# Moving the high half of one weight-panel split from GpSimd to the Scalar engine

A Trainium2 kernel in raw Bass, reviewed for correctness before it was run.

## The reference

~~~python
import math
import jax, jax.numpy as jnp
from jax import lax
import numpy as np
D_MODEL = 1024
BATCH = 1
SEQ = 1024
DEPTH = 1
HEAD_DIM = 64
NSA_HEADS = 4
NSA_KV_HEADS = 1
NSA_GROUP = NSA_HEADS // NSA_KV_HEADS
CMP_BLOCK = 32
CMP_STRIDE = 16
SEL_BLOCK = 32
SEL_TOPK = 4
WINDOW = 512
FORCE_SCORE = 1.0e4
S5_WIDTH = 256
S5_GROUP = 16
S5_GROUPS = S5_WIDTH // S5_GROUP
S5_STATE = 64
SB_HEADS = 4
D_FF = 2048
CONV_WIDTH = 3
Q_BLOCK = 128
NORM_EPS = 1e-6
NEG_INF = -1e30
N_BRANCHES = 3
NSA_Q = NSA_HEADS * HEAD_DIM
NSA_KV = NSA_KV_HEADS * HEAD_DIM
SB_WIDTH = SB_HEADS * HEAD_DIM
OFF_NSA_Q = 0
OFF_CMP = OFF_NSA_Q + NSA_Q
OFF_SEL = OFF_CMP + 2 * NSA_KV
OFF_WIN = OFF_SEL + 2 * NSA_KV
OFF_NSA_G = OFF_WIN + 2 * NSA_KV
OFF_S5 = OFF_NSA_G + NSA_HEADS * 3
OFF_SB = OFF_S5 + S5_WIDTH
OFF_MG = OFF_SB + 3 * SB_WIDTH
IN_COLS = OFF_MG + N_BRANCHES * D_MODEL
kernel_name = 'hybrid_nsa_s5_stickbreak_convffn'
def rms_norm(x, gain):
    xf = x.astype(jnp.float32)
    y = xf * lax.rsqrt(jnp.mean(xf * xf, axis=-1, keepdims=True) + NORM_EPS)
    return (y * gain.astype(jnp.float32)).astype(x.dtype)
def alibi_slopes(n):
    return jnp.asarray(2.0 ** (-8.0 * np.arange(1, n + 1) / n), dtype=jnp.float32)
def split_heads(a, n):
    return a.reshape(a.shape[0], a.shape[1], n, HEAD_DIM)
def nsa_mixer(q, kc, vc, ks, vs, kw, vw, gate_logits, q_gain, k_gain, cmp_pe, cmp_wk, cmp_wv):
    B, L = q.shape[0], q.shape[1]
    f32 = jnp.float32
    scale = HEAD_DIM ** -0.5
    q = rms_norm(q, q_gain).reshape(B, L, NSA_KV_HEADS, NSA_GROUP, HEAD_DIM)
    slopes = alibi_slopes(NSA_HEADS).reshape(NSA_KV_HEADS, NSA_GROUP)
    n_cmp = (L - CMP_BLOCK) // CMP_STRIDE + 1
    cmp_start = jnp.arange(n_cmp) * CMP_STRIDE
    cmp_idx = cmp_start[:, None] + jnp.arange(CMP_BLOCK)[None, :]
    pe = cmp_pe[:, None, :]
    k_blocks = kc[:, cmp_idx] + pe
    v_blocks = vc[:, cmp_idx] + pe
    k_cmp = rms_norm(jnp.einsum('bnlhd,hlde->bnhe', k_blocks, cmp_wk), k_gain[0])
    v_cmp = jnp.einsum('bnlhd,hlde->bnhe', v_blocks, cmp_wv)
    cmp_end = cmp_start + CMP_BLOCK - 1
    n_sel = L // SEL_BLOCK
    top_k = min(SEL_TOPK, n_sel)
    ks = rms_norm(ks, k_gain[1])
    ks_blk = ks.reshape(B, n_sel, SEL_BLOCK, NSA_KV_HEADS, HEAD_DIM).transpose(0, 3, 1, 2, 4)
    vs_blk = vs.reshape(B, n_sel, SEL_BLOCK, NSA_KV_HEADS, HEAD_DIM).transpose(0, 3, 1, 2, 4)
    sel_start = jnp.arange(n_sel) * SEL_BLOCK
    sel_ids = jnp.arange(n_sel)
    overlap = jnp.clip(jnp.minimum(cmp_start[:, None] + CMP_BLOCK, sel_start[None, :] + SEL_BLOCK)
                       - jnp.maximum(cmp_start[:, None], sel_start[None, :]), 0).astype(f32) / CMP_BLOCK
    kw = rms_norm(kw, k_gain[2])
    kw_pad = jnp.pad(kw, ((0, 0), (WINDOW, 0), (0, 0), (0, 0)))
    vw_pad = jnp.pad(vw, ((0, 0), (WINDOW, 0), (0, 0), (0, 0)))
    gates = jax.nn.sigmoid(gate_logits.astype(f32)).reshape(B, L, NSA_KV_HEADS, NSA_GROUP, 3)
    bi = jnp.arange(B)[:, None, None, None]
    hi = jnp.arange(NSA_KV_HEADS)[None, :, None, None]
    def block(n):
        t0 = n * Q_BLOCK
        qb = lax.dynamic_slice_in_dim(q, t0, Q_BLOCK, axis=1)
        t = t0 + jnp.arange(Q_BLOCK)
        s = jnp.einsum('bqhgd,bnhd->bhgqn', qb, k_cmp).astype(f32) * scale
        dist = t[:, None] - cmp_end[None, :]
        ok = dist >= 0
        s = jnp.where(ok, s - slopes[:, :, None, None] * dist.astype(f32), NEG_INF)
        p_cmp = jax.nn.softmax(s, axis=-1) * ok
        o_cmp = jnp.einsum('bhgqn,bnhd->bqhgd', p_cmp.astype(v_cmp.dtype), v_cmp)
        imp = jnp.einsum('bhgqn,ns->bhqs', p_cmp, overlap)
        cur = t // SEL_BLOCK
        ok_sel = sel_start[None, :] <= t[:, None]
        forced = (sel_ids[None, :] == 0) | (sel_ids[None, :] == cur[:, None])
        score = jnp.where(ok_sel, jnp.where(forced, FORCE_SCORE, imp), -1.0)
        _, idx = lax.top_k(score, top_k)
        k_sel = ks_blk[bi, hi, idx]
        v_sel = vs_blk[bi, hi, idx]
        pos = idx[..., None] * SEL_BLOCK + jnp.arange(SEL_BLOCK)
        dist = t[None, None, :, None, None] - pos
        ok = (dist >= 0)[:, :, None]
        s = jnp.einsum('bqhgd,bhqkld->bhgqkl', qb, k_sel).astype(f32) * scale
        s = jnp.where(ok, s - slopes[None, :, :, None, None, None] * dist[:, :, None].astype(f32), NEG_INF)
        p = jax.nn.softmax(s, axis=(-2, -1))
        o_sel = jnp.einsum('bhgqkl,bhqkld->bqhgd', p.astype(v_sel.dtype), v_sel)
        kb = lax.dynamic_slice_in_dim(kw_pad, t0, WINDOW + Q_BLOCK, axis=1)
        vb = lax.dynamic_slice_in_dim(vw_pad, t0, WINDOW + Q_BLOCK, axis=1)
        kpos = t0 - WINDOW + jnp.arange(WINDOW + Q_BLOCK)
        dist = t[:, None] - kpos[None, :]
        ok = (dist >= 0) & (dist < WINDOW) & (kpos[None, :] >= 0)
        s = jnp.einsum('bqhgd,bkhd->bhgqk', qb, kb).astype(f32) * scale
        s = jnp.where(ok, s - slopes[:, :, None, None] * dist.astype(f32), NEG_INF)
        p = jax.nn.softmax(s, axis=-1)
        o_win = jnp.einsum('bhgqk,bkhd->bqhgd', p.astype(vb.dtype), vb)
        g = lax.dynamic_slice_in_dim(gates, t0, Q_BLOCK, axis=1)
        o = g[..., 0:1] * o_cmp + g[..., 1:2] * o_sel + g[..., 2:3] * o_win
        return o.astype(q.dtype)
    out = lax.map(block, jnp.arange(L // Q_BLOCK))
    return jnp.moveaxis(out, 0, 1).reshape(B, L, NSA_Q)
def s5_mixer(u, a_re, a_im, log_dt, b_re, b_im, c_re, c_im, d_skip, w_glu):
    B, L = u.shape[0], u.shape[1]
    f32 = jnp.float32
    ug = u.astype(f32).reshape(B, L, S5_GROUPS, S5_GROUP)
    dt = jnp.exp(log_dt.astype(f32))[:, None]
    A = lax.complex(a_re.astype(f32), a_im.astype(f32))
    A_bar = jnp.exp(dt * A)
    B_c = lax.complex(b_re.astype(f32), b_im.astype(f32))
    B_bar = ((A_bar - 1.0) / A)[..., None] * B_c
    C_c = lax.complex(c_re.astype(f32), c_im.astype(f32))
    bu = jnp.einsum('blgc,gpc->blgp', ug.astype(B_bar.dtype), B_bar)
    def combine(e1, e2):
        a1, b1 = e1
        a2, b2 = e2
        return a1 * a2, a2 * b1 + b2
    a_seq = jnp.broadcast_to(A_bar, (1, L, S5_GROUPS, S5_STATE))
    _, states = lax.associative_scan(combine, (a_seq, bu), axis=1)
    y = jnp.real(jnp.einsum('blgp,gcp->blgc', states, C_c)) + d_skip.astype(f32) * ug
    y = jax.nn.gelu(y.reshape(B, L, S5_WIDTH)).astype(u.dtype)
    return y * jax.nn.sigmoid(y @ w_glu)
def stick_breaking_mixer(q, k, v):
    B, L = q.shape[0], q.shape[1]
    f32 = jnp.float32
    q = q * jnp.asarray(HEAD_DIM ** -0.5, q.dtype)
    upper = (jnp.arange(Q_BLOCK)[:, None] >= jnp.arange(Q_BLOCK)[None, :]).astype(f32)
    outs = []
    for n in range(L // Q_BLOCK):
        nk = n + 1
        t0 = n * Q_BLOCK
        qb = q[:, t0:t0 + Q_BLOCK]
        kp = k[:, :nk * Q_BLOCK]
        vp = v[:, :nk * Q_BLOCK]
        t = t0 + jnp.arange(Q_BLOCK)
        causal = jnp.arange(nk * Q_BLOCK)[None, :] < t[:, None]
        z = jnp.einsum('bqhd,bshd->bhqs', qb, kp).astype(f32)
        log_keep = jnp.where(causal, jax.nn.log_sigmoid(-z), 0.0)
        r_in = jnp.einsum('bhqmj,js->bhqms',
                          log_keep.reshape(B, SB_HEADS, Q_BLOCK, nk, Q_BLOCK), upper)
        tot = r_in[..., 0]
        later = lax.cumsum(tot, axis=3, reverse=True) - tot
        r = (r_in + later[..., None]).reshape(B, SB_HEADS, Q_BLOCK, nk * Q_BLOCK)
        weight = jnp.where(causal, jnp.exp(jnp.minimum(z + r, 0.0)), 0.0)
        outs.append(jnp.einsum('bhqs,bshd->bqhd', weight.astype(v.dtype), vp))
    return jnp.concatenate(outs, axis=1).reshape(B, L, SB_WIDTH)
def conv_ffn(h, w_up, conv_w, conv_b, w_down):
    u = h @ w_up
    c = u.shape[-1]
    u = lax.conv_general_dilated(u, conv_w[:, None, :].astype(u.dtype), window_strides=(1,),
                                 padding=[(CONV_WIDTH - 1, 0)], dimension_numbers=('NWC', 'WIO', 'NWC'),
                                 feature_group_count=c) + conv_b
    gate, val = jnp.split(u, 2, axis=-1)
    return (jax.nn.gelu(gate) * val) @ w_down
def setup_inputs(seed: int = 0) -> dict:
    key = jax.random.key(seed)
    ks = jax.random.split(key, 32)
    f32 = jnp.float32
    def nrm(k, shape, scale):
        return jax.random.normal(k, shape, f32) * scale
    hd = HEAD_DIM
    return {
        'x': nrm(ks[0], (BATCH, SEQ, D_MODEL), 1.0),
        'norm_mix': 1.0 + nrm(ks[1], (DEPTH, D_MODEL), 0.05),
        'w_in': nrm(ks[2], (DEPTH, D_MODEL, IN_COLS), D_MODEL ** -0.5),
        'nsa_q_gain': 1.0 + nrm(ks[3], (DEPTH, hd), 0.05),
        'nsa_k_gain': 1.0 + nrm(ks[4], (DEPTH, 3, hd), 0.05),
        'cmp_pe': nrm(ks[5], (DEPTH, CMP_BLOCK, hd), 0.1),
        'cmp_wk': nrm(ks[6], (DEPTH, NSA_KV_HEADS, CMP_BLOCK, hd, hd), (CMP_BLOCK * hd) ** -0.5),
        'cmp_wv': nrm(ks[7], (DEPTH, NSA_KV_HEADS, CMP_BLOCK, hd, hd), (CMP_BLOCK * hd) ** -0.5),
        's5_a_re': -0.5 + nrm(ks[8], (DEPTH, S5_GROUPS, S5_STATE), 0.01),
        's5_a_im': math.pi * jnp.arange(S5_STATE, dtype=f32) + nrm(ks[9], (DEPTH, S5_GROUPS, S5_STATE), 0.01),
        's5_log_dt': jax.random.uniform(ks[10], (DEPTH, S5_GROUPS), f32, math.log(1e-3), math.log(1e-1)),
        's5_b_re': nrm(ks[11], (DEPTH, S5_GROUPS, S5_STATE, S5_GROUP), (2 * S5_GROUP) ** -0.5),
        's5_b_im': nrm(ks[12], (DEPTH, S5_GROUPS, S5_STATE, S5_GROUP), (2 * S5_GROUP) ** -0.5),
        's5_c_re': nrm(ks[13], (DEPTH, S5_GROUPS, S5_GROUP, S5_STATE), S5_STATE ** -0.5),
        's5_c_im': nrm(ks[14], (DEPTH, S5_GROUPS, S5_GROUP, S5_STATE), S5_STATE ** -0.5),
        's5_d': nrm(ks[15], (DEPTH, S5_GROUPS, S5_GROUP), 1.0),
        's5_w_glu': nrm(ks[16], (DEPTH, S5_WIDTH, S5_WIDTH), S5_WIDTH ** -0.5),
        'w_br_nsa': nrm(ks[17], (DEPTH, NSA_Q, D_MODEL), NSA_Q ** -0.5),
        'w_br_s5': nrm(ks[18], (DEPTH, S5_WIDTH, D_MODEL), S5_WIDTH ** -0.5),
        'w_br_sb': nrm(ks[19], (DEPTH, SB_WIDTH, D_MODEL), SB_WIDTH ** -0.5),
        'w_out': nrm(ks[20], (DEPTH, D_MODEL, D_MODEL), D_MODEL ** -0.5),
        'norm_ffn': 1.0 + nrm(ks[21], (DEPTH, D_MODEL), 0.05),
        'w_up': nrm(ks[22], (DEPTH, D_MODEL, 2 * D_FF), D_MODEL ** -0.5),
        'conv_w': nrm(ks[23], (DEPTH, CONV_WIDTH, 2 * D_FF), CONV_WIDTH ** -0.5),
        'conv_b': nrm(ks[24], (DEPTH, 2 * D_FF), 0.02),
        'w_down': nrm(ks[25], (DEPTH, D_FF, D_MODEL), D_FF ** -0.5),
    }
def reference(x, norm_mix, w_in, nsa_q_gain, nsa_k_gain, cmp_pe, cmp_wk, cmp_wv,
              s5_a_re, s5_a_im, s5_log_dt, s5_b_re, s5_b_im, s5_c_re, s5_c_im, s5_d, s5_w_glu,
              w_br_nsa, w_br_s5, w_br_sb, w_out, norm_ffn, w_up, conv_w, conv_b, w_down):
    B, L, _ = x.shape
    for i in range(DEPTH):
        h = rms_norm(x, norm_mix[i])
        proj = h @ w_in[i]
        q_a = split_heads(proj[..., OFF_NSA_Q:OFF_NSA_Q + NSA_Q], NSA_HEADS)
        kc = split_heads(proj[..., OFF_CMP:OFF_CMP + NSA_KV], NSA_KV_HEADS)
        vc = split_heads(proj[..., OFF_CMP + NSA_KV:OFF_SEL], NSA_KV_HEADS)
        ks_ = split_heads(proj[..., OFF_SEL:OFF_SEL + NSA_KV], NSA_KV_HEADS)
        vs_ = split_heads(proj[..., OFF_SEL + NSA_KV:OFF_WIN], NSA_KV_HEADS)
        kw = split_heads(proj[..., OFF_WIN:OFF_WIN + NSA_KV], NSA_KV_HEADS)
        vw = split_heads(proj[..., OFF_WIN + NSA_KV:OFF_NSA_G], NSA_KV_HEADS)
        nsa_gates = proj[..., OFF_NSA_G:OFF_S5]
        u_s5 = proj[..., OFF_S5:OFF_SB]
        q_c = split_heads(proj[..., OFF_SB:OFF_SB + SB_WIDTH], SB_HEADS)
        k_c = split_heads(proj[..., OFF_SB + SB_WIDTH:OFF_SB + 2 * SB_WIDTH], SB_HEADS)
        v_c = split_heads(proj[..., OFF_SB + 2 * SB_WIDTH:OFF_MG], SB_HEADS)
        merge_g = jax.nn.sigmoid(proj[..., OFF_MG:].reshape(B, L, N_BRANCHES, D_MODEL))
        o_a = nsa_mixer(q_a, kc, vc, ks_, vs_, kw, vw, nsa_gates, nsa_q_gain[i], nsa_k_gain[i],
                        cmp_pe[i], cmp_wk[i], cmp_wv[i])
        o_b = s5_mixer(u_s5, s5_a_re[i], s5_a_im[i], s5_log_dt[i], s5_b_re[i], s5_b_im[i],
                       s5_c_re[i], s5_c_im[i], s5_d[i], s5_w_glu[i])
        o_c = stick_breaking_mixer(q_c, k_c, v_c)
        merged = (merge_g[:, :, 0] * (o_a @ w_br_nsa[i])
                  + merge_g[:, :, 1] * (o_b @ w_br_s5[i])
                  + merge_g[:, :, 2] * (o_c @ w_br_sb[i]))
        x = x + merged @ w_out[i]
        x = x + conv_ffn(rms_norm(x, norm_ffn[i]), w_up[i], conv_w[i], conv_b[i], w_down[i])
    return x
_drawn_inputs = setup_inputs
def setup_inputs(seed=0):
    import zlib
    import numpy as np
    out = dict(_drawn_inputs(seed))
    spreads = {}
    factors = {'nsa_q_gain': 6.822,
     'nsa_k_gain': 8.0,
     's5_a_re': 64.0,
     's5_a_im': 26.36,
     's5_log_dt': 26.888,
     's5_b_re': 36.832,
     's5_b_im': 37.144,
     's5_c_re': 37.144,
     's5_c_im': 37.256,
     'conv_b': 3.85}
    for name, (base, spread) in spreads.items():
        noise = np.random.default_rng([zlib.crc32(name.encode()), seed]).standard_normal(out[name].shape)
        drawn = base * np.exp(spread * noise) if base else spread * noise
        out[name] = __import__('jax').numpy.asarray(drawn.astype(out[name].dtype))
    for name, factor in factors.items():
        out[name] = (out[name] * factor).astype(out[name].dtype)
    return out
~~~

## The kernel before

This version passed the check below.

Parts that the change does not touch are left out, as marked.

~~~python
from contextlib import ExitStack
import concourse.bass as bass
from concourse import mybir
F32 = mybir.dt.float32
F32R = mybir.dt.float32r
BF16 = mybir.dt.bfloat16
I32 = mybir.dt.int32
ALU = mybir.AluOpType
ACT = mybir.ActivationFunctionType
AX = mybir.AxisListType
P = 128
D = 1024
L = 1024
KC = D // P
TB = L // P
HALF = 512
HD = 64
NH = 4
N_CMP = (L - 32) // 16 + 1
N_SEL = L // 32
TOPK = 4
FF = 2048
S5_CHUNK = 8
EPS = 1e-6
NEG = -1e30
FORCE = 1e4
SLOPES = [2.0 ** (-8.0 * (h + 1) / NH) for h in range(NH)]
SCALE = HD ** -0.5
GELU = ACT.Gelu_apprx_tanh
TWO_PI = 6.283185307179586
PI_A = 6.28125
PI_B = 0.0019350051879882812
PI_C = 3.0199159819567e-07
MAGIC = 12582912.0
OFF_Q, OFF_CMP, OFF_SEL, OFF_G, OFF_S5 = 0, 256, 384, 640, 652
OFF_SB, OFF_MG = 908, 1676
PANELS = [("col", OFF_S5), ("col", OFF_S5 + P)]
PANELS += [("col", OFF_SB + P * i) for i in range(4)]
PANELS += [("row", (OFF_SB + 512, 0)), ("row", (OFF_SB + 512, 1))]
P_S5MERGE = len(PANELS)
PANELS += [("merge", (1, j)) for j in range(4)]
P_NSAPROJ = len(PANELS)
PANELS += [("col", OFF_CMP), ("row", (OFF_Q, 0)), ("row", (OFF_Q, 1)),
           ("kvg", (OFF_SEL, 0)), ("kvg", (OFF_SEL, 1))]
PANELS += [("merge", (1, j)) for j in range(4, 8)]
P_SBMERGE = len(PANELS)
PANELS += [("merge", (2, j)) for j in range(8)]
P_NSAMERGE = len(PANELS)
PANELS += [("merge", (0, j)) for j in range(8)]
P_OUT = len(PANELS)
PANELS += [("out", (g, i)) for g in range(2) for i in range(4)]
NP = len(PANELS)
SLOT = 1280
SWAP = NP % 2
NKV = 268
KV_ORDER = (4, 5, 6, 7, 0, 1, 2, 3)
def merge_panel(q):
    if q < 8:
        return P_S5MERGE + q if q < 4 else P_NSAPROJ + 5 + q - 4
    return (P_SBMERGE if q < 16 else P_NSAMERGE) + q % 8
def program(nc, x, norm_mix, w_in, nsa_q_gain, nsa_k_gain, cmp_pe, cmp_wk, cmp_wv,
            s5_a_re, s5_a_im, s5_log_dt, s5_b_re, s5_b_im, s5_c_re, s5_c_im, s5_d, s5_w_glu,
            w_br_nsa, w_br_s5, w_br_sb, w_out, norm_ffn, w_up, conv_w, conv_b, w_down, out, x2_dram):
    ctx = ExitStack()
    with ctx:
        def sb(name, shape, dt=F32, at=ctx):
            return at.enter_context(nc.sbuf_tensor(name, shape, dt))
        def sem(name):
            return ctx.enter_context(nc.semaphore(name))
        ps = ctx.enter_context(nc.psum_tensor("ps", [P, 8, HALF], F32))
        hTh = sb("hTh", [P, KC, L], F32R)
        hTl = sb("hTl", [P, KC, L], F32R)
        raw = sb("raw", [P, 2, SLOT])
        wh = sb("wh", [P, 2, SLOT], F32R)
        wl = sb("wl", [P, 2, SLOT], F32R)
        zero1 = sb("zero1", [P, 1])
        ident = sb("ident", [P, P])
        ident16 = sb("ident16", [P, P], BF16)
        strict_mask = sb("strict_mask", [P, P], BF16)
        diag_mask = sb("diag_mask", [P, P], BF16)
        edge_mask = sb("edge_mask", [P, P], BF16)
        cmp_mask = sb("cmp_mask", [P, TB, N_CMP], BF16)
        cmp_ok = sb("cmp_ok", [P, N_CMP])
        sel_m = sb("sel_m", [P, TB, N_SEL], BF16)
# ... lines 85 to 167 left out
        UNITS = [(h2, q) for h2 in (0, 2) for q in range(2)]
        STEPS = []
# ... lines 170 to 173 left out
        NS = len(STEPS)
        NJ = NS // 2
        UNIT_END = {j: STEPS[2 * j][0] for j in range(NJ) if j == NJ - 1 or STEPS[2 * j + 2][0] != STEPS[2 * j][0]}
        TWO_BANKS = 26
        W_SLOT = [c % 4 for c in range(NS)]
        T_BANK = [2 if c < TWO_BANKS else 2 + c % 2 for c in range(NS)]
        OUT_BANK = [3, 3, 7, 7]
# ... lines 181 to 186 left out
        SB_FILLS = [(q, k) for q in range(4) for k in (0, 1, 2, 3, 8, 4, 5, 6, 7, 9)]
# ... lines 188 to 202 left out
        NB = NH * N_CMP
# ... lines 204 to 232 left out
        def n_prod(kind, arg):
# ... lines 234 to 241 left out
            return 8 if arg[1] == 3 else 1
        def n_elem(kind):
            return {"col": 1024, "row": 1024, "kvg": 4 * NKV, "merge": 1280, "out": 1024}[kind]
        prod_after, n = [], 0
# ... lines 246 to 254 left out
        lag_dram = nc.dram_tensor("lag_keep", (16, 16, S5_CHUNK, 16), F32, kind="Internal").ap()
# ... lines 256 to 258 left out
        ROWS, PIECES = [], []
# ... lines 260 to 266 left out
        NPC = len(PIECES)
        ROW_END = {end: row for row, (n, br, h, end) in enumerate(ROWS)}
        PARTNER = {(ROWS[row][:3], kb): i for i, (row, kb, nb, off) in enumerate(PIECES)}
        PV_OPS = [i for i, (row, *rest) in enumerate(PIECES) if ROWS[row][2] % 2]
        PV_EVEN = {i: PARTNER[ROWS[PIECES[i][0]][:2] + (ROWS[PIECES[i][0]][2] - 1,), PIECES[i][1]] for i in PV_OPS}
        PV_COUNT = {}
        for count, i in enumerate(PV_OPS):
            PV_COUNT[i] = PV_COUNT[PV_EVEN[i]] = count + 1
        N_END = {end: n for n, br, h, end in ROWS if h == NH - 1 and br == "sel"}
        FILLS = 100
        fills = [("fill", k) for k in range(FILLS)]
        ONE_GATE_BANK = (0, 1, 2, 3, 8, 4, 5, 6, 7, 9)
# ... lines 279 to 285 left out
        PLAN = fills[0:4] + [("q", n) for n in range(TB)] + fills[4:14] + [("cs", 0), ("cs", 1), ("half", 0)] + fills[14:22]
# ... lines 287 to 292 left out
        LAG_EXP, LAG_SCALE, LAG_T, LAG_PV, LAG_OUT = 1, 2, 5, 6, 7
# ... lines 294 to 317 left out
        def _(eng):
# ... lines 319 to 337 left out
            def load_s5():
                s5col = lambda a: a[0].rearrange("(i g) p -> (g p) i", g=2)
                dt_v = s5_log_dt[0].rearrange("(i g o) -> g i o", g=2, o=1)
                for g in range(2):
                    load(sm(2)[64 * g:64 * g + 64].rearrange("p (i o) -> p i o", o=1),
                         dt_v[g:g + 1].broadcast_to((64, 8, 1)), "s5_in")
                load(sm(0), s5col(s5_a_re), "s5_in")
                load(sm(1), s5col(s5_a_im), "s5_in")
# ... lines 346 to 348 left out
                for ri, c in enumerate((s5_c_re, s5_c_im)):
                    load(craw[ri].rearrange("p (m s) -> p m s", m=2), c[0].rearrange("(m a) c s -> (a c) m s", m=2), "s5_in")
            for p, (kind, arg) in enumerate(PANELS):
                if p >= 2:
                    eng.wait_ge(S("w_split"), p - 1)
                dst = raw[:, p % 2, :]
                landing = S(f"w_in{p % 2}")
                if kind == "col":
                    eng.dma_start(dst[:, 0:1024].rearrange("p (k n) -> p k n", k=KC),
                                  w_in[0, :, arg:arg + P].rearrange("(k p) n -> p k n", p=P)).then_inc(landing, 16)
                elif kind == "row":
                    c0, i = arg
                    eng.dma_start(dst[:, 0:1024].rearrange("p (k n) -> p k n", k=4),
                                  w_in[0, i * 512:(i + 1) * 512, c0:c0 + 256].rearrange("(k p) n -> p k n", p=P)
                                  ).then_inc(landing, 16)
                elif kind == "kvg":
                    c0, i = arg
                    eng.dma_start(dst[:, 0:4 * NKV].rearrange("p (k n) -> p k n", k=4),
                                  w_in[0, i * 512:(i + 1) * 512, c0:c0 + NKV].rearrange("(k p) n -> p k n", p=P)
                                  ).then_inc(landing, 16)
                elif kind == "merge":
                    b, j = arg
                    c0 = OFF_MG + b * D + j * P
                    eng.dma_start(dst[:, 0:1024].rearrange("p (k n) -> p k n", k=KC),
                                  w_in[0, :, c0:c0 + P].rearrange("(k p) n -> p k n", p=P)).then_inc(landing, 16)
                    eng.dma_start(dst[:, 1024:1280].rearrange("p (k n) -> p k n", k=2),
                                  w_mix[b][0, :, j * P:(j + 1) * P].rearrange("(k p) n -> p k n", p=P)
# ... lines 376 to 413 left out
            def load_up(j, k):
                eng.dma_start(raw[:, k ^ SWAP, 0:1024].rearrange("p (k n) -> p k n", k=KC),
                              w_up[0, :, bass.ds(j * P + k * FF, P)].rearrange("(k p) n -> p k n", p=P)
                              ).then_inc(S(f"up_in{k}"), 16)
            for k in range(2):
                eng.wait_ge(S("w_split"), NP - 1 + k)
                load_up(0, k)
            eng.wait_ge(S("x2_part"), 16)
# ... lines 422 to 428 left out
            for d in range(16):
# ... lines 430 to 432 left out
                else:
                    eng.wait_ge(S("dn_split"), d - 1)
                eng.dma_start(raw[:, (d % 2) ^ SWAP, 0:1024].rearrange("p (k n) -> p k n", k=2),
                              w_down[0, i * 256:(i + 1) * 256, g * HALF:(g + 1) * HALF]
                              .rearrange("(k p) n -> p k n", p=P)).then_inc(S(f"dn_in{d % 2}"), 16)
                if d == 3:
                    eng.wait_ge(S("act_done"), 16)
                    eng.wait_ge(S("dn_used"), 1)
                    eng.wait_ge(S("x2_saved"), 32)
                    for r in range(2):
                        eng.dma_start(res[r], x2_dram[:, r * HALF:(r + 1) * HALF]
                                      .rearrange("(t p) d -> p t d", p=P)).then_inc(S("res_in"), 16)
            for g in range(2):
                for q in range(4):
                    eng.wait_ge(S("y_added"), 8 * g + 2 * q + 2)
                    eng.dma_start(out[0, q * 256:(q + 1) * 256, g * HALF:(g + 1) * HALF]
                                  .rearrange("(t p) d -> p t d", p=P), res[g][:, 2 * q:2 * q + 2, :]
                                  ).then_inc(S("stored"), 16)
            eng.wait_ge(S("stored"), 128)
        @block.gpsimd
        def _(eng):
            seq = [0]
            def then(ins):
                seq[0] += 1
                ins.then_inc(S("pool_seq"), 1)
                eng.wait_ge(S("pool_seq"), seq[0])
            def select(out_, pattern, op, fill, base, mult):
                then(eng.affine_select(out=out_, in_=out_, pattern=pattern, compare_op=op, fill=fill,
                                       base=base, channel_multiplier=mult))
            then(eng.memset(ident[:, :], 0.0))
            select(ident[:, :], [[-1, P]], ALU.not_equal, 1.0, 0, 1)
            then(eng.memset(zero1[:, :], 0.0))
            eng.tensor_copy(ident16[:, :], ident[:, :]).then_inc(S("ident_ready"), 1)
            then(eng.memset(row_even, 1.0))
            select(row_even, [[-32, 4]], ALU.is_ge, 0.0, 0, 1)
            eng.affine_select(out=row_even, in_=row_even, pattern=[[32, 4]], compare_op=ALU.is_ge, fill=0.0,
                              base=15, channel_multiplier=-1).then_inc(S("row_even"), 1)
            def split(p, n, s_in, v_in, s_hi, s_lo):
                eng.wait_ge(s_in, v_in)
                eng.tensor_tensor(wh[:, p, 0:n], raw[:, p, 0:n], zero1[:, 0:1].broadcast_to((P, n)),
                                  ALU.add).then_inc(s_hi[0], 1)
                eng.wait_ge(*s_hi)
                eng.tensor_tensor(wl[:, p, 0:n], raw[:, p, 0:n], wh[:, p, 0:n].bitcast(F32),
                                  ALU.subtract).then_inc(s_lo, 1)
            def split_panel(p):
                if p >= 2:
                    eng.wait_ge(S("prod"), prod_after[p - 2] + (p == 2))
                split(p % 2, n_elem(PANELS[p][0]), S(f"w_in{p % 2}"), landed[p], (S("w_hi"), p + 1), S("w_split"))
            split_panel(0)
            split_panel(1)
            then(eng.memset(strict_mask[:, :], 0.0))
            select(strict_mask[:, :], [[-1, P]], ALU.is_gt, NEG, 0, 1)
            then(eng.memset(diag_mask[:, :], 0.0))
            select(diag_mask[:, :], [[-1, P]], ALU.is_ge, NEG, 0, 1)
            then(eng.memset(edge_mask[:, :], 0.0))
            select(edge_mask[:, :], [[1, P]], ALU.is_gt, NEG, 0, -1)
            then(eng.memset(cmp_mask[:, :, :], 0.0))
            select(cmp_mask[:, :, :], [[P, TB], [-16, N_CMP]], ALU.is_ge, NEG, -31, 1)
            then(eng.memset(cmp_ok[:, :], 1.0))
            select(cmp_ok[:, :], [[-16, N_CMP]], ALU.is_ge, 0.0, -31, 1)
            then(eng.memset(sel_m[:, :, :], 1.0))
            select(sel_m[:, :, :], [[P, TB], [-32, N_SEL]], ALU.is_ge, 0.0, -32, 1)
            then(eng.memset(sel_m[:, :, 0:1], 0.0))
            then(eng.memset(sel_a[:, :, :], 0.0))
            select(sel_a[:, :, :], [[P, TB], [-32, N_SEL]], ALU.is_ge, FORCE, -32, 1)
            select(sel_a[:, :, :], [[P, TB], [-32, N_SEL]], ALU.is_ge, -1.0, 0, 1)
            eng.memset(sel_a[:, :, 0:1], FORCE).then_inc(S("consts"), 1)
            split_panel(2)
            eng.wait_ge(S("n1xn"), TB)
            eng.memset(s5w[:, 4096:6144], 0.0).then_inc(S("toep_zero"), 1)
            for p in range(3, P_NSAPROJ + 9):
                split_panel(p)
            eng.wait_ge(S("normed"), 1)
            eng.wait_ge(S("w_split"), P_NSAPROJ + 9)
            then(eng.memset(kselT[64:P, :], 0.0))
            then(eng.memset(kwinT[64:96, :], 0.0))
            then(eng.iota(kselT[64:65, :], pattern=[[1, L]], base=0, channel_multiplier=0,
                          allow_small_or_imprecise_dtypes=True))
            then(eng.iota(kwinT[64:65, :], pattern=[[1, L]], base=0, channel_multiplier=0,
# ... lines 512 to 524 left out
            for h in range(NH):
                then(eng.memset(qT[64:65, :, h, :], SLOPES[h]))
            eng.memset(zero1[:, :], 0.0).then_inc(S("nsa_consts"), 1)
            eng.wait_ge(S("nsa_consts"), 1)
            for p in range(P_NSAPROJ + 9, NP):
                split_panel(p)
            for k in range(2):
                eng.wait_ge(S("prod"), prod_after[NP - 2 + k])
                split(k ^ SWAP, 1024, S(f"up_in{k}"), 16, (S("up_hi"), k + 1), S("up_split"))
            with eng.Fori(1, 16) as j:
                for k in range(2):
                    eng.wait_ge(S("up_done"), 2 * j + (k - 1))
                    split(k ^ SWAP, 1024, S(f"up_in{k}"), 16 * j + 16, (S("up_hi"), 2 * j + (k + 1)), S("up_split"))
            for d in range(16):
                if d < 2:
                    eng.wait_ge(S("up_done"), 31 + d)
                else:
                    dn_consumed(eng, d - 2)
                split((d % 2) ^ SWAP, 1024, S(f"dn_in{d % 2}"), 16 * (d // 2 + 1), (S("dn_hi"), d + 1), S("dn_split"))
        @block.tensor
        def _(eng):
# ... lines 546 to 564 left out
            def panel_ready(p):
                eng.wait_ge(S("w_split"), p + 1)
            def col_half(p, hf, bank, part=None, low=None):
                s = p % 2
                for kc in range(KC) if part is None else (2 * part, 2 * part + 1):
                    w = slice(kc * P, (kc + 1) * P)
                    t = slice(hf * HALF, (hf + 1) * HALF)
                    if low is not None:
                        eng.wait_ge(S("n1lo"), low + kc + 1)
                    ins = mm3(ps[:, bank, :], wh[:, s, w], wl[:, s, w], hTh[:, kc, t], hTl[:, kc, t],
                              kc == 0, kc == KC - 1)
                if part in (None, 3):
                    ins.then_inc(S("prod"), 1)
            def row_panels(p, bank_free):
                for i in range(2):
                    panel_ready(p + i)
                    s = (p + i) % 2
                    for b in range(4):
                        if i == 0:
                            bank_free(b)
                        for r in range(2):
                            tb = 2 * b + r
                            for k in range(4):
# ... lines 588 to 590 left out
                                ins = mm3(ps[:, b, r * 256:(r + 1) * 256], hTh[:, kc, t], hTl[:, kc, t],
                                          wh[:, s, w], wl[:, s, w], kc == 0 and r == 0, kc == KC - 1)
                        if i == 1:
                            ins.then_inc(S("prod"), 1)
                    if i == 0:
                        ins.then_inc(S("prod"), 1)
            def merge_piece(q, piece):
                p = merge_panel(q)
# ... lines 599 to 611 left out
            def branch_half(q, hf):
# ... lines 613 to 627 left out
                for k in range(2):
                    w = slice(1024 + k * P, 1024 + (k + 1) * P)
                    t = slice(hf * HALF, (hf + 1) * HALF)
                    ins = mm3(ps[:, 6 if q < 4 else b0 + 2 + hf, :], wh[:, s, w], wl[:, s, w], br_h[:, k, t], br_l[:, k, t],
                              k == 0, k == 1)
                ins.then_inc(S("prod"), 1)
            def c_transposes():
                eng.wait_ge(S("cpack_ready"), 1)
# ... lines 636 to 834 left out
            for i in range(2):
                panel_ready(p + 3 + i)
                s = (p + 3 + i) % 2
                for tb in KV_ORDER:
# ... lines 839 to 850 left out
                    if i == 1:
                        ins.then_inc(S("prod"), 1)
                if i == 0:
                    ins.then_inc(S("prod"), 1)
            eng.wait_ge(S("kv_read"), 1)
            for q in range(4, 6):
# ... lines 857 to 876 left out
            def fill(k):
# ... lines 878 to 899 left out
                for k in range(2):
                    w = slice(1024 + k * P, 1024 + (k + 1) * P)
                    t = slice(hf * HALF, (hf + 1) * HALF)
                    ins = mm3(ps[:, 2 if q >= 8 else 2 + hf, :], wh[:, p % 2, w], wl[:, p % 2, w], br_h[:, k, t], br_l[:, k, t],
                              k == 0, k == 1)
                ins.then_inc(S("prod"), 1)
            def x_free(i):
                if i < 2:
# ... lines 908 to 1017 left out
            for g in range(2):
                for i in range(4):
# ... lines 1020 to 1022 left out
                    for tb in (4, 5, 6, 7, 0, 1, 2, 3) if g == 0 and i == 0 else range(TB):
# ... lines 1024 to 1033 left out
                        for k in range(2):
# ... lines 1035 to 1038 left out
                            ah, al = (first_h[:, kc, t], first_l[:, kc, t]) if kc < 3 else (hTh[:, kc, t], hTl[:, kc, t])
                            ins = mm3(ps[:, tb, :], ah, al, wh[:, s, w], wl[:, s, w], kc == 0, kc == KC - 1)
                        if i == 3:
                            ins.then_inc(S("prod"), 1)
                    if i < 3:
                        ins.then_inc(S("prod"), 1)
            def up_half(jj, u, k, hf, low=None):
                for kc in range(KC):
                    if low is not None:
                        eng.wait_ge(S("n2lo"), low + kc + 1)
                    w = slice(kc * P, (kc + 1) * P)
                    t = slice(hf * HALF, (hf + 1) * HALF)
                    ins = mm3(ps[:, 4 * u + 2 * k + hf, :], wh[:, k ^ SWAP, w], wl[:, k ^ SWAP, w],
                              hTh[:, kc, t], hTl[:, kc, t], kc == 0, kc == KC - 1)
                if hf:
# ... lines 1054 to 1074 left out
            for d in range(16):
                g, i = d // 8, d % 8
                eng.wait_ge(S("dn_split"), d + 1)
                for tb in range(TB):
# ... lines 1079 to 1083 left out
                    for k in range(2):
# ... lines 1085 to 1089 left out
                        ah, al = (early_h[:, cg, t], early_l[:, cg, t]) if cg < 2 else (hTh[:, cg % 8, t], hTl[:, cg % 8, t])
                        ins = mm3(ps[:, tb, :], ah, al, wh[:, (d % 2) ^ SWAP, w], wl[:, (d % 2) ^ SWAP, w], cg % 16 == 0, cg % 16 == 15)
                    if i == 7:
                        ins.then_inc(S("y_ready"), 1)
# ... lines 1094 to 1096 left out
        def _(eng):
# ... lines 1098 to 1103 left out
                for tb in range(t0, t1 + 1):
                    if tb < t1:
                        source_ready(tb)
                        if tb >= 6:
                            eng.wait_ge(S(tag + "ps"), 8)
                        eng.activation(xn[tb % 6], merged[:, tb, :], ACT.Square,
                                       accum_out=rowss[:, 0, tb:tb + 1]).then_inc(S(tag + "ss"), 1)
                    if tb > t0:
                        eng.wait_ge(S(tag + "ms"), tb)
                        eng.activation(rowss[:, 1, tb - 1:tb], rowss[:, 1, tb - 1:tb], ACT.Sqrt
                                       ).then_inc(S(tag + "rt"), 1)
            def norm_high(tag, gain, hf):
                for g in range(hf * KC, hf * KC + KC):
                    c = g % KC
                    eng.wait_ge(S(tag + "ps"), g + 1)
                    eng.activation(hTh[:, c, hf * HALF:(hf + 1) * HALF], ps[:, n_bank(g), :], ACT.Copy,
                                   scale=gain[:, c:c + 1]).then_inc(S(tag + "hi"), 1)
            x_ready = lambda tb: eng.wait_ge(S(f"x_in{tb}"), 16)
            norm_tiles("n1", x_ready, 0, 4)
            eng.wait_ge(S("gain_in"), 16)
            norm_high("n1", gain1, 0)
            norm_tiles("n1", x_ready, 4, TB)
            norm_high("n1", gain1, 1)
            def evac(m):
                t = slice(m % 2 * HALF, (m % 2 + 1) * HALF)
                if m < 4:
                    dst = uT[:, m // 2, t]
                elif m < 12:
                    dst = (qS if m < 8 else kS)[:, m // 2 % 2, t]
                else:
                    dst = vS[:, 2 * (m - 12):2 * (m - 12) + 2, :].rearrange("p a b -> p (a b)")
                eng.wait_ge(S("prod"), [1, 3, 2, 4][m] if m < 4 else m + 1 if m < 12 else prod_before(7) + m - 11)
                eng.activation(dst, ps[:, m % 4, :], ACT.Copy, scale=SCALE if 4 <= m < 8 else 1.0).then_inc(S("main_free"), 1)
            eng.wait_ge(S("s5_in"), 16 * 9)
            eng.activation(sm(4), sm(2), ACT.Exp).then_inc(S("s5_dt"), 1)
            evac(0)
            evac(2)
            evac(1)
            eng.wait_ge(S("s5_angles"), 1)
            eng.activation(sm(14), sm(5), ACT.Tanh, scale=0.5).then_inc(S("s5_tanh"), 1)
            eng.activation(sm(12), sm(8), ACT.Sin)
            eng.activation(sm(13), sm(9), ACT.Sin).then_inc(S("s5_sin"), 1)
            evac(3)
            evac(4)
            evac(5)
            for b in range(4):
                eng.wait_ge(S("uc_ps"), b + 1)
                eng.activation(u_chunk[:, :, 2 * b:2 * b + 2, :].rearrange("p g s c -> p s g c"),
                               ps[:, 4 + b, :].rearrange("p (s g c) -> p s g c", s=2, g=16), ACT.Copy
                               ).then_inc(S("uc_read"), 1)
            evac(6)
            evac(7)
            for b in range(4):
                eng.wait_ge(S("ug_ps"), b + 1)
                eng.activation(u_grp[:, 4 * b:4 * b + 4, :].rearrange("p g j -> p (g j)"), ps[:, 4 + b, :], ACT.Copy
                               ).then_inc(S("ug_read"), 1)
            evac(8)
            evac(9)
            eng.wait_ge(S("lag_ps"), 1)
            eng.activation(g_lag, ps[:, 0, 0:256], ACT.Copy).then_inc(S("lag_read"), 1)
            for b in range(4):
                eng.wait_ge(S("wst_ps"), b + 1)
                eng.activation(w_in_st[:, b // 2, b % 2 * 4:b % 2 * 4 + 4, :].rearrange("p i n -> p (i n)"),
                               ps[:, 4 + b, :], ACT.Copy).then_inc(S("wst_read"), 1)
            for m in range(10, 16):
                evac(m)
            def merge_gate(q, hf):
                p = merge_panel(q)
                th = th_s5 if q < 7 else th_nsa
                eng.wait_ge(S("prod"), prod_before(p) + gate_prod(q, hf))
                if 1 <= q <= 8:
                    eng.wait_ge(S("br_read"), 2 * (q - 1) + hf + 1)
# ... lines 1176 to 1188 left out
            def sb_wT(c):
                eng.wait_ge(S("wT_ps"), c + 1)
                if c >= 2:
                    eng.wait_ge(S("pv_done"), c // 2)
                eng.activation(wT[c % 2][:, c_left(c):HALF], ps[:, T_BANK[c], c_left(c):HALF], ACT.Copy
                               ).then_inc(S("wT_read"), 1)
            eng.wait_ge(S("x_ready"), 2)
# ... lines 1196 to 1204 left out
                        sb_wT(2 * j - 2 + e)
                if j == S5_Y + 2:
                    for m in range(2):
                        eng.wait_ge(S("y_read"), 2 * m + 2)
                        eng.activation(mixT[:, m, :], mixT[:, m, :], GELU).then_inc(S("yg_ready"), 1)
                if j == S5_GLU + 1:
                    for k in range(4):
                        eng.wait_ge(S("glu_ps"), k + 1)
                        eng.activation(gl[k], ps[:, 4 + k, :], ACT.Sigmoid).then_inc(S("glu_sig"), 1)
            eng.wait_ge(S("qk_ms"), 1)
            eng.activation(small[:, 48:96], small[:, 0:48], ACT.Sqrt).then_inc(S("qk_rt"), 1)
            eng.wait_ge(S("kv_read"), 2)
            eng.activation(gates[:, :, :].rearrange("p a b -> p (a b)"), gates[:, :, :].rearrange("p a b -> p (a b)"),
                           ACT.Sigmoid).then_inc(S("gates_ready"), 1)
            for q in range(4, 6):
                for hf in range(2):
                    merge_gate(q, hf)
            eng.wait_ge(S("kc_ms"), 1)
            eng.activation(small[0:N_CMP, 162:163], small[0:N_CMP, 161:162], ACT.Sqrt).then_inc(S("kc_rt"), 1)
            for op in PLAN:
                kind, n = op[0], op[1]
                if kind == "fill" and fill_piece(n)[1] in (3, 7):
                    merge_gate(fill_piece(n)[0], fill_piece(n)[1] // 4)
                elif kind == "q" and n % 2:
                    eng.wait_ge(S("q_ps"), n + 1)
                    eng.wait_ge(S("cmp_done"), 2)
                    eng.activation(qT[0:HD, n, :, :].rearrange("p h q -> p (h q)"), ps[0:HD, 4 + n % 4, :], ACT.Copy
                                   ).then_inc(S("q_odd"), 1)
                elif kind == "split":
                    eng.wait_ge(S("prod"), prod_after[merge_panel(7)])
                    eng.wait_ge(S("o_read"), 4)
                    for k in range(2):
                        eng.activation(br_h[:, k, :], mixT[:, k, :], ACT.Copy).then_inc(S("mix_hi"), 1)
                elif kind == "half":
                    eng.wait_ge(S("pc_sub"), n + 1)
                    flat = arena2[:, 0:4 * NB]
                    eng.activation(flat, flat, ACT.Exp).then_inc(S("pc_exp"), 1)
                elif kind == "pc":
                    eng.wait_ge(S("pc_fill"), n + 1)
                    if n >= 2:
                        eng.wait_ge(S("pvc_done"), n - 1)
                    i = n + n // 4
                    eng.activation(pcT[n % 2][0:N_CMP, :], ps[0:N_CMP, 4 + i % 2, :], ACT.Copy
                                   ).then_inc(S("pcT_read"), 1)
                elif kind == "exp":
                    end = ROWS[n][3]
                    eng.wait_ge(S("max_ready"), n + 1)
                    if end >= 4:
                        eng.wait_ge(S("pT_ps"), end - 3)
                    else:
                        eng.wait_ge(S("pvc_done"), TB)
                        eng.wait_ge(S("mk_fill"), 2)
                    for i in range(NPC):
                        row, kb, nb, off = PIECES[i]
                        d = 2 * (n % 4) + off // 4
                        if row == n:
                            eng.activation(prow(i, nb), ps[:, 4 + i % 3, 0:nb * P], ACT.Exp,
                                           bias=neg_max[:, n % 8:n % 8 + 1], accum_out=den[:, d:d + 1]
                                           ).then_inc(S("p_exp"), 1)
                elif kind == "tp":
                    eng.wait_ge(S("pT_ps"), n + 1)
                    if n >= 4:
                        eng.wait_ge(S("pv_nsa"), PV_COUNT[n - 4])
                    nb = PIECES[n][2]
                    src = ps[:, 1, 0:nb * P]
                    if n % 4 >= 2:
                        src = src.rearrange("p (t d) -> p t d", d=HD)
                    eng.activation(pT_slot(n % 4, nb), src, ACT.Copy).then_inc(S("pT_read"), 1)
            def mixed_high(j):
                eng.wait_ge(S("merge_done"), 16 + 2 * j + 2)
                dst = first_h[:, j, :] if j < 3 else hTh[:, j, :]
                eng.activation(dst, merged[:, j, :], ACT.Copy, scale=0.5).then_inc(S("mT_hi"), 1)
            for q in range(16, 24):
                for hf in range(2):
                    merge_gate(q, hf)
                if 17 <= q < 20:
                    mixed_high(q - 17)
            eng.wait_ge(S("prod"), prod_after[P_OUT - 1])
            for j in range(3, KC):
                mixed_high(j)
# ... lines 1285 to 1308 left out
            for cg in range(2):
                eng.wait_ge(S("act_done"), 14)
                eng.activation(early_h[:, cg, :], act[:, cg, :], ACT.Copy).then_inc(S("dn_hi_x"), 1)
            for u in range(2):
                ffn_pair(7, u, False)
            for cg in range(2, 32):
# ... lines 1315 to 1319 left out
                if cg == 8:
                    eng.wait_ge(S("act_done"), 16)
                eng.activation(hTh[:, cg % 8, :], act[:, cg % 16, :], ACT.Copy).then_inc(S("dn_hi_x"), 1)
        @block.vector
        def _(eng):
# ... lines 1325 to 1330 left out
            def over(ap, shape):
                return ap.broadcast_to(shape)
            def norm_tiles(tag, t0, t1, before=lambda tb: None):
                for tb in range(t0, t1 + 1):
                    if tb < t1:
# ... lines 1336 to 1339 left out
                    if tb > t0:
                        t = tb - 1
                        eng.wait_ge(S(tag + "rt"), t + 1)
                        then(eng.reciprocal(rowss[:, 2, t:t + 1], rowss[:, 1, t:t + 1]))
                        ts(xn[t % 6], merged[:, t, :], rowss[:, 2, t:t + 1], None, ALU.mult
                           ).then_inc(S(tag + "xn"), 1)
            def norm_low(tag, gain, hf):
# ... lines 1347 to 1367 left out
            ts(row_mask[:, 1:2], row_mask[:, 0:1], -1.0, 1.0, ALU.mult, ALU.add)
            then(ts(sm(7), sm(7), MAGIC, None, ALU.subtract))
            for part in (PI_A, PI_B, PI_C):
                then(stt(sm(6), sm(7), -part, sm(6), ALU.mult, ALU.add))
            then(ts(sm(8), sm(6), 0.5, None, ALU.mult))
            then(ts(sm(10), sm(8), -1.0, None, ALU.mult))
            then(tt(sm(10), sm(10), sm(8), ALU.min))
            ts(sm(9), sm(10), TWO_PI / 4, None, ALU.add).then_inc(S("s5_angles"), 1)
            eng.wait_ge(S("s5_sin"), 1)
            eng.wait_ge(S("s5_tanh"), 1)
# ... lines 1378 to 1415 left out
            def evac(m, value):
                eng.wait_ge(S("prod"), value)
                hf = m % 2
                t = slice(hf * HALF, (hf + 1) * HALF)
# ... lines 1420 to 1471 left out
            eng.tensor_copy(cT[0], ps[:, 0, 0:256]).then_inc(S("cT_read"), 1)
            ts(cT[1], ps[:, 0, 256:512], -1.0, None, ALU.mult).then_inc(S("cT_read"), 1)
            powers(e_pow, p_rev, b_bar, (ALU.subtract, ALU.add)).then_inc(S("e_ready"), 1)
            eng.wait_ge(S("cT_read"), 2)
# ... lines 1476 to 1548 left out
            def merge(q, halves=(0, 1)):
                p = merge_panel(q)
                th = th_s5 if q < 7 else th_nsa
                for hf in halves:
                    t = slice(hf * HALF, (hf + 1) * HALF)
                    bank = 6 if q < 4 else 2 if 8 <= q < 16 else 6 + hf if q < 6 else 2 + hf
                    eng.wait_ge(S("th_done"), 2 * q + hf + 1)
                    eng.wait_ge(S("prod"), prod_before(p) + branch_prod(q, hf))
                    dst = merged[:, q % 8, t] if q < 8 else th[:, t]
                    stt(dst, th[:, t], 1.0, ps[:, bank, :], ALU.add, ALU.mult).then_inc(S("br_read"), 1)
# ... lines 1559 to 1621 left out
            for i, tb in enumerate(KV_ORDER):
                eng.wait_ge(S("prod"), prod_before(P_NSAPROJ + 4) + i + 1)
                eng.tensor_copy(kv_tok[:, tb, :], ps[:, tb, 0:256])
                if i % 4 == 3:
# ... lines 1626 to 1667 left out
            def compressed(hb):
# ... lines 1669 to 1708 left out
                then(ts(imp, repl[:, :, 0:32], -9.0, -1.0, ALU.is_equal, ALU.add))
                ts(mbias, imp, -NEG, None, ALU.mult).then_inc(S("mask_ready"), 1)
            def row_max(i):
                row, kb, nb, off = PIECES[i]
# ... lines 1713 to 1724 left out
            def scale_row(row):
# ... lines 1726 to 1735 left out
                p = prow(first, PIECES[end][3] + PIECES[end][2])
                ts(p, p, c, None, ALU.mult).then_inc(S("p_scaled"), 1)
            for op in PLAN:
                kind, n = op[0], op[1]
# ... lines 1740 to 1772 left out
            eng.wait_ge(S("on_read"), TB)
            eng.wait_ge(S("prod"), prod_after[P_SBMERGE + 7])
            for k in range(2):
                then(eng.tensor_copy(br_h[:, k, :], mixT[:, k, :]))
# ... lines 1777 to 1788 left out
            def x2_part(g, tb):
                eng.wait_ge(S("prod"), prod_before(P_OUT + 4 * g + 3) + tb + 1)
                a = merged[:, tb, g * HALF:(g + 1) * HALF]
                tt(a, a, ps[:, tb, :], ALU.add).then_inc(S("x2_part"), 1)
# ... lines 1793 to 1843 left out
_INS = ['x', 'norm_mix', 'w_in', 'nsa_q_gain', 'nsa_k_gain', 'cmp_pe', 'cmp_wk', 'cmp_wv',
        's5_a_re', 's5_a_im', 's5_log_dt', 's5_b_re', 's5_b_im', 's5_c_re', 's5_c_im', 's5_d', 's5_w_glu',
        'w_br_nsa', 'w_br_s5', 'w_br_sb', 'w_out', 'norm_ffn', 'w_up', 'conv_w', 'conv_b', 'w_down']
def kernel(**inputs):
# ... lines 1848 to 1853 left out
    for name in _INS:
        a = _np.ascontiguousarray(inputs[name])
        arrays[f"in_{name}"] = a
        args.append(nc.dram_tensor(f"in_{name}", a.shape, _mybir.dt.from_np(a.dtype), kind="ExternalInput").ap())
    out = nc.dram_tensor("out_x", (1, L, D), F32, kind="ExternalOutput").ap()
    x2 = nc.dram_tensor("x2_keep", (L, D), F32, kind="Internal").ap()
# ... lines 1860 to 1863 left out
~~~

## The change

Each weight panel is split into a rounded float32r high part `wh` and a remainder `wl`, both made on GpSimd. The change lets panels listed in `HIGH_ON_ACT` have the high part copied by the Scalar engine, while GpSimd only does the subtraction. One panel is listed, the second stick-breaking merge panel. Its copy sits after the existing `br_h` split, where the Scalar engine already waits for the panel two places earlier to be consumed, so GpSimd gets a shorter job there.

~~~diff
--- before.py
+++ after.py
@@ -47,8 +47,9 @@
 PANELS += [("merge", (2, j)) for j in range(8)]
 P_NSAMERGE = len(PANELS)
 PANELS += [("merge", (0, j)) for j in range(8)]
 P_OUT = len(PANELS)
+HIGH_ON_ACT = [P_SBMERGE + 1]
 PANELS += [("out", (g, i)) for g in range(2) for i in range(4)]
 NP = len(PANELS)
 SLOT = 1280
 SWAP = NP % 2
@@ -467,15 +468,19 @@
             select(row_even, [[-32, 4]], ALU.is_ge, 0.0, 0, 1)
             eng.affine_select(out=row_even, in_=row_even, pattern=[[32, 4]], compare_op=ALU.is_ge, fill=0.0,
                               base=15, channel_multiplier=-1).then_inc(S("row_even"), 1)
             def split(p, n, s_in, v_in, s_hi, s_lo):
-                eng.wait_ge(s_in, v_in)
-                eng.tensor_tensor(wh[:, p, 0:n], raw[:, p, 0:n], zero1[:, 0:1].broadcast_to((P, n)),
-                                  ALU.add).then_inc(s_hi[0], 1)
+                if s_in:
+                    eng.wait_ge(s_in, v_in)
+                    eng.tensor_tensor(wh[:, p, 0:n], raw[:, p, 0:n], zero1[:, 0:1].broadcast_to((P, n)),
+                                      ALU.add).then_inc(s_hi[0], 1)
                 eng.wait_ge(*s_hi)
                 eng.tensor_tensor(wl[:, p, 0:n], raw[:, p, 0:n], wh[:, p, 0:n].bitcast(F32),
                                   ALU.subtract).then_inc(s_lo, 1)
             def split_panel(p):
+                if p in HIGH_ON_ACT:
+                    split(p % 2, n_elem(PANELS[p][0]), None, 0, (S("w_hi"), p + 1), S("w_split"))
+                    return
                 if p >= 2:
                     eng.wait_ge(S("prod"), prod_after[p - 2] + (p == 2))
                 split(p % 2, n_elem(PANELS[p][0]), S(f"w_in{p % 2}"), landed[p], (S("w_hi"), p + 1), S("w_split"))
             split_panel(0)
@@ -1133,8 +1138,13 @@
                 else:
                     dst = vS[:, 2 * (m - 12):2 * (m - 12) + 2, :].rearrange("p a b -> p (a b)")
                 eng.wait_ge(S("prod"), [1, 3, 2, 4][m] if m < 4 else m + 1 if m < 12 else prod_before(7) + m - 11)
                 eng.activation(dst, ps[:, m % 4, :], ACT.Copy, scale=SCALE if 4 <= m < 8 else 1.0).then_inc(S("main_free"), 1)
+            def panel_high(p):
+                n = n_elem(PANELS[p][0])
+                eng.wait_ge(S("prod"), prod_after[p - 2] + (p == 2))
+                eng.wait_ge(S(f"w_in{p % 2}"), landed[p])
+                eng.activation(wh[:, p % 2, 0:n], raw[:, p % 2, 0:n], ACT.Copy).then_inc(S("w_hi"), 1)
             eng.wait_ge(S("s5_in"), 16 * 9)
             eng.activation(sm(4), sm(2), ACT.Exp).then_inc(S("s5_dt"), 1)
             evac(0)
             evac(2)
@@ -1234,8 +1244,9 @@
                     eng.wait_ge(S("prod"), prod_after[merge_panel(7)])
                     eng.wait_ge(S("o_read"), 4)
                     for k in range(2):
                         eng.activation(br_h[:, k, :], mixT[:, k, :], ACT.Copy).then_inc(S("mix_hi"), 1)
+                    panel_high(P_SBMERGE + 1)
                 elif kind == "half":
                     eng.wait_ge(S("pc_sub"), n + 1)
                     flat = arena2[:, 0:4 * NB]
                     eng.activation(flat, flat, ACT.Exp).then_inc(S("pc_exp"), 1)
~~~

## The check

The check is the build for the chip, then a run in the instruction-level simulator with its race detector on. The run must end, and the outputs must be finite and agree with the reference within bounds. The ways it can end:

A. it passes
B. a data race: two accesses to the same memory (SBUF, PSUM or DRAM) that nothing orders, a PSUM bank conflict among them
C. a semaphore race: a wait that different increments can meet, or an increment or clear that is not ordered with a wait and can change what the wait sees
D. deadlock or hang: instructions wait on each other for ever, whether the build finds the cycle, the simulator stops, or the run times out
E. NaN or inf turns up in an output or on the way
F. wrong values: finite, but they differ from the reference by more than the check allows
G. a read of memory that was never written or still holds another tile's data, or an access out of bounds
H. the build refuses the kernel: no space, an operand or instruction that the hardware rules do not allow, or a check of the builder such as low-precision accumulation
I. the chip stops the program with an error

## The review, before the run

**Numbers.** `P_S5MERGE` = 8, `P_NSAPROJ` = 12, `P_SBMERGE` = 21 and `NP` = 45. The moved panel is p = 22, in slot 0. Panel p-2 = 20 is `merge_panel(7)`, so the wait on `prod_after[p - 2]` repeats one that the "split" op has already made.

**`w_hi`, the riskiest place.** Until now only GpSimd raised this semaphore, one step per panel, and it waited on its own step each time. Now the Scalar engine adds the step for panel 22.

GpSimd's wait for panel 22 is `w_hi >= 23`. That needs the 22 GpSimd steps for panels 0 to 21 plus the Scalar step, so this wait is exact.

The wait for panel 21 is `w_hi >= 22`, and it is meant for GpSimd's own add into `wh[:, 1, :]`. `panel_high(22)` waits for two things:
- `prod_after[20]` shows that panel 20 was split and consumed, hence `w_hi >= 21`.
- `w_in0 >= landed[22]` shows that the load of panel 22 landed. The sync engine issues it after `w_split >= 21`, which again covers only panels 0 to 20.

Neither wait says that GpSimd has finished, or even started, the high part of panel 21. If the Scalar step comes first, the count goes from 21 to 22. GpSimd then passes the wait for panel 21 on the wrong increment, and the subtract may read `wh[:, 1, :]` while the add is still writing it. The skill's GPSIMD Engine Reference says that consecutive Pool instructions are not a barrier between its cores, so this wait matters.

**Could another edge order it?** TensorE reaches panel 21 at its first q = 8 fill, fill 20 if the 100 fills cover q = 6 to 15 in tens. There `w_split >= 22` proves that GpSimd is past the doubtful wait. A Scalar wait on any later TensorE result, before "split", would close the hole. `merge_gate(8, 0)` at fill 23 or a "pc" op after `fills[14:22]` would do.

The Scalar ops of `PLAN` known to come earlier are the odd "q" copies, "half" 0 and the gates of q = 6 and 7, and none of them reaches fill 20. "split" must come before the q = 8 branch piece, and its exact place in `PLAN` is not shown. If it directly follows `fills[14:22]`, no such edge exists. In practice GpSimd probably finishes panel 21 much earlier, because it waits only on `prod_after[19]`. The values would then be right, but a race detector judges order rather than elapsed time.

**Slot reuse, safe.** The Scalar write to `wh[:, 0, :]` follows TensorE's last read of panel 20. GpSimd's write to `wl[:, 0, :]` no longer has its own `prod` wait, but inherits it through `w_hi >= 23`. `raw` slot 0 is reloaded for panel 24 only after `w_split >= 23`, which follows both readers.

**Counts, safe.** Panel 22 still gives one `w_hi` step and one `w_split` step. Later GpSimd steps resume at 24, so the `w_hi` targets of later panels are unchanged.

**Deadlock, unlikely.** The load of panel 22 needs only `w_split >= 21` in the visible code. GpSimd stops at panel 22 until the Scalar engine reaches "split", and that op needs panel 20 consumed, not panel 22. TensorE needs panel 22 only at q = 9, after q = 8's branch, which already depends on "split". Hidden waits on the sync engine are the only remaining doubt.

**Shapes and numerics, safe.** `n_elem("merge")` is 1280, equal to `SLOT`, and `landed[22]` should count both DMAs. Scalar `ACT.Copy` into float32r is already used for `hTh`. Any rounding difference in the high part is taken up by `raw - wh`. Copy adds no new activation function and touches no PSUM bank.

**Least trust:** `.then_inc(S("w_hi"), 1)` in `panel_high`, set against GpSimd's preceding wait for panel 21.

Chances: A 39%, B 6%, C 47%, D 4%, E 0.5%, F 1.5%, G 0.5%, H 1%, I 0.5%.

Forecast: C

## The result

The version failed with a semaphore race.

~~~text
SemaphoreRace: Activation (I-8053) increments semaphore 140:w_hi from 22 to 23 and is not ordered after Pool (I-522)'s wait for it >= 22, which can be met by Pool (I-520) (incremented it to 22) and also by this update: on hardware the wait may pass after either.
~~~

## The repair

A later version passed the same check. Against the failing version:

~~~diff
--- before.py
+++ after.py
@@ -1239,18 +1239,19 @@
                     eng.wait_ge(S("q_ps"), n + 1)
                     eng.wait_ge(S("cmp_done"), 2)
                     eng.activation(qT[0:HD, n, :, :].rearrange("p h q -> p (h q)"), ps[0:HD, 4 + n % 4, :], ACT.Copy
                                    ).then_inc(S("q_odd"), 1)
                 elif kind == "split":
                     eng.wait_ge(S("prod"), prod_after[merge_panel(7)])
                     eng.wait_ge(S("o_read"), 4)
                     for k in range(2):
                         eng.activation(br_h[:, k, :], mixT[:, k, :], ACT.Copy).then_inc(S("mix_hi"), 1)
+                    eng.wait_ge(S("w_split"), P_SBMERGE + 1)
                     panel_high(P_SBMERGE + 1)
                 elif kind == "half":
                     eng.wait_ge(S("pc_sub"), n + 1)
                     flat = arena2[:, 0:4 * NB]
                     eng.activation(flat, flat, ACT.Exp).then_inc(S("pc_exp"), 1)
                 elif kind == "pc":
                     eng.wait_ge(S("pc_fill"), n + 1)
                     if n >= 2:
                         eng.wait_ge(S("pvc_done"), n - 1)
~~~

## Why

**The fault.** The change gave `w_hi` a second incrementing engine without ordering the new increment after a wait that GpSimd still makes on the same count. Before it, only GpSimd raised `w_hi` in the printed code, once per panel, and it waited on its own step each time with `eng.wait_ge(*s_hi)`. Now `panel_high` on the Scalar engine ends in `.then_inc(S("w_hi"), 1)`.

**The numbers.** Counting the panel list gives `P_S5MERGE` = 8, `P_NSAPROJ` = 12 and `P_SBMERGE` = 21. `HIGH_ON_ACT` therefore names panel 22. Panel 21 stays wholly on GpSimd: its add is the 22nd step of `w_hi`, and its subtract waits for `(S("w_hi"), p + 1)`, that is, 22. For panel 22 GpSimd only waits for 23 and subtracts.

The Scalar step comes after `eng.wait_ge(S("prod"), prod_after[p - 2] + (p == 2))` and the `w_in0` wait. The first covers the use of panel 20. The second covers a load that, in the visible code, is issued after `w_split` reaches 21, so again after panels 0 to 20. Both prove 21 steps of `w_hi`, and neither proves that GpSimd has passed its wait for 22.

Two orders are therefore allowed. In one, GpSimd's add raises the count to 22 and the Scalar copy raises it to 23. In the other, the Scalar copy makes it 22 and GpSimd's wait for panel 21 passes on that step, although the add it was meant to cover is not known to be complete.

The message says this. Pool I-520 is the step to 22, which by the count is panel 21's add. Pool I-522 carries the wait for at least 22. Activation I-8053 raises the count from 22 to 23. In this run the add came first, and the checker objected because nothing forces that order.

The wait of panel 22 itself is sound. A count of 23 needs the 22 GpSimd steps and the Scalar step, in either order.

**The repair.** It is one line, `eng.wait_ge(S("w_split"), P_SBMERGE + 1)`, placed before `panel_high(P_SBMERGE + 1)`. Each `w_split` step follows a subtract on GpSimd, and the 22nd is panel 21's. Panel 22 cannot supply an earlier one, because its subtract waits for `w_hi` at 23, which needs the Scalar step. So `w_split >= 22` shows that panel 21's subtract has finished, and with it that the wait for `w_hi >= 22` has passed. The Scalar increment can no longer meet that wait.

This cures the fault. It adds a real edge from the waiter to the second incrementer, so the wait can again be met only by the add it guards. It adds no cycle, as the passing run confirms: panel 21's split needs panel 19 consumed, its own load and the GpSimd work in front of it (the `normed` wait and the NSA constants), while the "split" op already waits for panel 20 to be consumed. The repaired version passed, so no other part of the change needed correction.

A separate semaphore for the Scalar step, with the later `w_hi` targets lowered by one, should also remove the ambiguity (not run).

**Not settled.** The failing run stopped on the order. It does not show that the other order ever happens, or that a value came out wrong. The place of "split" in `PLAN` is on lines left out. The error itself shows that nothing earlier on the Scalar engine supplied the missing order.

## On a chip

The tool message says that on hardware the wait may pass after either increment; if it passes on the Scalar one, GpSimd's subtract for panel 21 has no completion wait on the add that fills `wh`. Whether it would read stale bytes is not shown: the skill's GPSIMD Engine Reference reports stale reads where a different core wrote the partitions, while here, by that page's partition split, each core reads what it wrote itself. How likely the early increment is in time cannot be read from the printed code: GpSimd's panel 21 waits on panel 19 and on its own load, and in program order it follows the `normed` wait and the NSA constants, part of which is on lines left out.

## The review in hindsight

The forecast and the named place were right. The deciding step was to list what the Scalar engine's two waits prove, "hence `w_hi >= 21`", and to set that against GpSimd's wait for 22 rather than only against the wait for 23 of the moved panel. The review also looked for an indirect edge through TensorE's first use of panel 21, and rightly kept apart probable timing and proven order. The position of "split" in `PLAN` was not visible, which explains the 39% left on a pass.

There are two flaws. The timing guess rests on panel 21 waiting "only on `prod_after[19]`", but it also waits for its load and follows GpSimd's `normed` wait and NSA constants in program order, so the guess was weaker than stated. The other concerns the skill page. The review says "consecutive Pool instructions are not a barrier between its cores, so this wait matters". The page's hazard is a read of partitions that a different core wrote. Both instructions of the split cover the same partitions of `wh`, so each core reads its own output. The page does not by itself show harm here, and the semaphore argument did not need it.

## What to carry to other kernels

When a second engine starts to increment a counting semaphore, check every wait on that count, the lower ones included, and not only the wait for the new step. For each lower wait, find an edge showing that the waiter has passed, or that the increments it is meant to count have landed, before the new increment can fire; proof that an older panel was consumed is not enough. A wait on something the waiter signals afterwards, as with `w_split` here, can supply that edge; check that no other increment can meet it. That the increments came in the intended order in one run does not show that anything forces that order.
